# Building part of the MLP weight hi/lo splits with accumulating DMAs instead of Vector subtractions

A Trainium2 kernel in Tile, reviewed for correctness before it was run.

## The reference

~~~python
import math
import jax, jax.numpy as jnp
from jax import lax
import numpy as np
D_MODEL = 2048
BATCH = 1
SEQ = 256
DEPTH = 2
HEAD_DIM = 128
N_HEADS_A = D_MODEL // HEAD_DIM
N_HEADS_B = D_MODEL // HEAD_DIM
N_KV_GROUPS = 4
HEADS_PER_GROUP = N_HEADS_B // N_KV_GROUPS
D_FF = 4 * D_MODEL
N_A_LAYERS = DEPTH // 2
N_B_LAYERS = DEPTH - N_A_LAYERS
Q_BLOCK = 128
CMP_BLOCK = 32
CMP_STRIDE = 16
CMP_HIDDEN = 256
SEL_BLOCK = 64
N_SELECTED = 16
SEL_RATIO = SEL_BLOCK // CMP_STRIDE
WINDOW = 512
N_BUCKETS = 32
REL_MAX_DIST = 2048
ALPHA = (2.0 * DEPTH) ** 0.25
BETA = (8.0 * DEPTH) ** -0.25
LN_EPS = 1e-5
FORCED_SCORE = 1e4
NEG_BIG = -1e30
kernel_name = "yoco_fox_nsa_deepnorm_trunk"
def layer_norm(x, g, b):
    xf = x.astype(jnp.float32)
    mu = jnp.mean(xf, axis=-1, keepdims=True)
    var = jnp.mean(jnp.square(xf - mu), axis=-1, keepdims=True)
    y = (xf - mu) * lax.rsqrt(var + LN_EPS)
    return (y * g + b).astype(x.dtype)
def masked_softmax(logits, mask):
    logits = jnp.where(mask, logits, NEG_BIG)
    m = jnp.max(logits, axis=-1, keepdims=True)
    e = jnp.where(mask, jnp.exp(logits - m), 0.0)
    return e / jnp.maximum(jnp.sum(e, axis=-1, keepdims=True), 1e-30)
def rel_bucket(dist):
    n = jnp.maximum(dist, 0)
    exact = N_BUCKETS // 2
    nf = jnp.maximum(n, 1).astype(jnp.float32)
    large = exact + (jnp.log(nf / exact) / math.log(REL_MAX_DIST / exact) * (N_BUCKETS - exact)).astype(jnp.int32)
    large = jnp.minimum(large, N_BUCKETS - 1)
    return jnp.where(n < exact, n, large)
def sq_relu_mlp(x, w1, w2):
    return jnp.square(jax.nn.relu(x @ w1)) @ w2
def fox_attention(x, w_in, b_f, w_o):
    B, S, _ = x.shape
    H, dh = N_HEADS_A, HEAD_DIM
    proj = x @ w_in
    q = proj[..., :H * dh].reshape(B, S, H, dh).transpose(0, 2, 1, 3) * (dh ** -0.5)
    k = proj[..., H * dh:2 * H * dh].reshape(B, S, H, dh).transpose(0, 2, 1, 3)
    v = proj[..., 2 * H * dh:3 * H * dh].reshape(B, S, H, dh).transpose(0, 2, 1, 3)
    log_f = jax.nn.log_sigmoid((proj[..., 3 * H * dh:] + b_f).astype(jnp.float32))
    cum = jnp.cumsum(log_f, axis=1).transpose(0, 2, 1)
    key_pos = jnp.arange(S)
    def block(i):
        t0 = i * Q_BLOCK
        t = t0 + jnp.arange(Q_BLOCK)
        qb = lax.dynamic_slice_in_dim(q, t0, Q_BLOCK, axis=2)
        cb = lax.dynamic_slice_in_dim(cum, t0, Q_BLOCK, axis=2)
        logits = jnp.einsum('bhqd,bhkd->bhqk', qb, k).astype(jnp.float32) + (cb[..., :, None] - cum[..., None, :])
        p = masked_softmax(logits, key_pos[None, :] <= t[:, None])
        o = jnp.einsum('bhqk,bhkd->bqhd', p.astype(v.dtype), v)
        return o.reshape(B, Q_BLOCK, H * dh)
    out = lax.map(block, jnp.arange(S // Q_BLOCK))
    out = out.transpose(1, 0, 2, 3).reshape(B, S, H * dh)
    return out @ w_o
def compress_blocks(kv_raw, pos, w1, w2):
    B, G, S, dh = kv_raw.shape
    chunks = kv_raw.reshape(B, G, S // CMP_STRIDE, CMP_STRIDE, dh)
    blocks = jnp.concatenate([chunks[:, :, :-1], chunks[:, :, 1:]], axis=3) + pos
    flat = blocks.reshape(B, G, blocks.shape[2], CMP_BLOCK * dh)
    return jax.nn.gelu(flat @ w1) @ w2
def shared_kv(h, kv_w, cmp_pos_k, cmp_pos_v, cmp_k_w1, cmp_k_w2, cmp_v_w1, cmp_v_w2):
    B, S, _ = h.shape
    kv = (h @ kv_w).reshape(B, S, 6, N_KV_GROUPS, HEAD_DIM).transpose(2, 0, 3, 1, 4)
    k_cmp = compress_blocks(kv[0], cmp_pos_k, cmp_k_w1, cmp_k_w2)
    v_cmp = compress_blocks(kv[1], cmp_pos_v, cmp_v_w1, cmp_v_w2)
    return k_cmp, v_cmp, kv[2], kv[3], kv[4], kv[5]
def nsa_attention(x, w_in, w_o, rel_bias, k_cmp, v_cmp, k_sel, v_sel, k_win, v_win):
    B, S, _ = x.shape
    H, G, R, dh = N_HEADS_B, N_KV_GROUPS, HEADS_PER_GROUP, HEAD_DIM
    proj = x @ w_in
    q = proj[..., :H * dh].reshape(B, S, G, R, dh).transpose(0, 2, 3, 1, 4) * (dh ** -0.5)
    gates = jax.nn.sigmoid(proj[..., H * dh:].astype(jnp.float32)).reshape(B, S, H, 3).astype(x.dtype)
    n_cmp = k_cmp.shape[2]
    n_sel_blocks = S // SEL_BLOCK
    n_top = min(N_SELECTED, n_sel_blocks)
    table = rel_bias.T.reshape(G, R, N_BUCKETS)
    cmp_end = jnp.arange(n_cmp) * CMP_STRIDE + CMP_BLOCK - 1
    k_win_p = jnp.pad(k_win, ((0, 0), (0, 0), (WINDOW, 0), (0, 0)))
    v_win_p = jnp.pad(v_win, ((0, 0), (0, 0), (WINDOW, 0), (0, 0)))
    b_idx = jnp.arange(B)[:, None, None, None]
    g_idx = jnp.arange(G)[:, None, None, None][None]
    g_idx = g_idx.reshape(1, G, 1, 1)
    gi = jnp.arange(G).reshape(1, G, 1, 1, 1)
    ri = jnp.arange(R).reshape(1, 1, R, 1, 1)
    j_blk = jnp.arange(n_sel_blocks)
    def block(i):
        t0 = i * Q_BLOCK
        t = t0 + jnp.arange(Q_BLOCK)
        qb = lax.dynamic_slice_in_dim(q, t0, Q_BLOCK, axis=3)
        d_c = t[:, None] - cmp_end[None, :]
        lg = jnp.einsum('bgrqd,bgnd->bgrqn', qb, k_cmp).astype(jnp.float32) + table[:, :, rel_bucket(d_c)]
        p_cmp = masked_softmax(lg, d_c >= 0)
        o_cmp = jnp.einsum('bgrqn,bgnd->bgrqd', p_cmp.astype(v_cmp.dtype), v_cmp)
        imp = jnp.pad(jnp.sum(p_cmp, axis=2), ((0, 0), (0, 0), (0, 0), (1, 1)))
        imp_sel = imp[..., :-1].reshape(B, G, Q_BLOCK, n_sel_blocks, SEL_RATIO).sum(-1) + imp[..., SEL_RATIO::SEL_RATIO]
        blk_t = t // SEL_BLOCK
        forced = (j_blk[None, :] == 0) | (j_blk[None, :] == blk_t[:, None]) | (j_blk[None, :] == blk_t[:, None] - 1)
        valid = j_blk[None, :] <= blk_t[:, None]
        score = jnp.where(forced, FORCED_SCORE, jnp.where(valid, imp_sel, -1.0))
        _, top = lax.top_k(score, n_top)
        tok = (top[..., None] * SEL_BLOCK + jnp.arange(SEL_BLOCK)).reshape(B, G, Q_BLOCK, n_top * SEL_BLOCK)
        ks = k_sel[b_idx, g_idx, tok]
        vs = v_sel[b_idx, g_idx, tok]
        d_s = t[:, None] - tok
        lg = jnp.einsum('bgrqd,bgqld->bgrql', qb, ks).astype(jnp.float32) + table[gi, ri, rel_bucket(d_s)[:, :, None]]
        p = masked_softmax(lg, (d_s >= 0)[:, :, None])
        o_sel = jnp.einsum('bgrql,bgqld->bgrqd', p.astype(vs.dtype), vs)
        kw = lax.dynamic_slice_in_dim(k_win_p, t0, WINDOW + Q_BLOCK, axis=2)
        vw = lax.dynamic_slice_in_dim(v_win_p, t0, WINDOW + Q_BLOCK, axis=2)
        s = t0 - WINDOW + jnp.arange(WINDOW + Q_BLOCK)
        d_w = t[:, None] - s[None, :]
        mask_w = (s[None, :] >= 0) & (d_w >= 0) & (d_w < WINDOW)
        lg = jnp.einsum('bgrqd,bgkd->bgrqk', qb, kw).astype(jnp.float32) + table[:, :, rel_bucket(d_w)]
        p = masked_softmax(lg, mask_w)
        o_win = jnp.einsum('bgrqk,bgkd->bgrqd', p.astype(vw.dtype), vw)
        to_bqhd = lambda o: o.transpose(0, 3, 1, 2, 4).reshape(B, Q_BLOCK, H, dh)
        g = lax.dynamic_slice_in_dim(gates, t0, Q_BLOCK, axis=1)
        out = g[..., 0:1] * to_bqhd(o_cmp) + g[..., 1:2] * to_bqhd(o_sel) + g[..., 2:3] * to_bqhd(o_win)
        return out.reshape(B, Q_BLOCK, H * dh)
    out = lax.map(block, jnp.arange(S // Q_BLOCK))
    out = out.transpose(1, 0, 2, 3).reshape(B, S, H * dh)
    return out @ w_o
def setup_inputs(seed: int = 0) -> dict:
    key = jax.random.key(seed)
    ks = jax.random.split(key, 24)
    D, dh, G = D_MODEL, HEAD_DIM, N_KV_GROUPS
    nrm = lambda k, shape, scale: jax.random.normal(k, shape, jnp.float32) * scale
    x = nrm(ks[0], (BATCH, SEQ, D), 1.0)
    fox_w_in = jnp.concatenate([
        nrm(ks[1], (N_A_LAYERS, D, 2 * N_HEADS_A * dh), D ** -0.5),
        nrm(ks[2], (N_A_LAYERS, D, N_HEADS_A * dh), BETA * D ** -0.5),
        nrm(ks[3], (N_A_LAYERS, D, N_HEADS_A), D ** -0.5),
    ], axis=-1)
    fox_b_f = 2.0 + nrm(ks[4], (N_A_LAYERS, N_HEADS_A), 1.0)
    fox_w_o = nrm(ks[5], (N_A_LAYERS, D, D), BETA * D ** -0.5)
    nsa_w_in = nrm(ks[6], (N_B_LAYERS, D, N_HEADS_B * dh + 3 * N_HEADS_B), D ** -0.5)
    nsa_w_o = nrm(ks[7], (N_B_LAYERS, D, D), BETA * D ** -0.5)
    slot_scale = jnp.array([1.0, BETA, 1.0, BETA, 1.0, BETA], jnp.float32)[None, :, None]
    kv_w = (nrm(ks[8], (D, 6, G * dh), D ** -0.5) * slot_scale).reshape(D, 6 * G * dh)
    cmp_pos_k = nrm(ks[9], (CMP_BLOCK, dh), 0.1)
    cmp_pos_v = nrm(ks[10], (CMP_BLOCK, dh), 0.1)
    cmp_k_w1 = nrm(ks[11], (CMP_BLOCK * dh, CMP_HIDDEN), (CMP_BLOCK * dh) ** -0.5)
    cmp_k_w2 = nrm(ks[12], (CMP_HIDDEN, dh), CMP_HIDDEN ** -0.5)
    cmp_v_w1 = nrm(ks[13], (CMP_BLOCK * dh, CMP_HIDDEN), (CMP_BLOCK * dh) ** -0.5)
    cmp_v_w2 = nrm(ks[14], (CMP_HIDDEN, dh), CMP_HIDDEN ** -0.5)
    rel_bias = nrm(ks[15], (N_BUCKETS, N_HEADS_B), 0.5)
    mlp_w1 = nrm(ks[16], (DEPTH, D, D_FF), D ** -0.5)
    mlp_w2 = nrm(ks[17], (DEPTH, D_FF, D), BETA * D_FF ** -0.5)
    ln1_g = 1.0 + nrm(ks[18], (DEPTH, D), 0.02)
    ln1_b = nrm(ks[19], (DEPTH, D), 0.02)
    ln2_g = 1.0 + nrm(ks[20], (DEPTH, D), 0.02)
    ln2_b = nrm(ks[21], (DEPTH, D), 0.02)
    return {"x": x, "fox_w_in": fox_w_in, "fox_b_f": fox_b_f, "fox_w_o": fox_w_o,
            "nsa_w_in": nsa_w_in, "nsa_w_o": nsa_w_o, "kv_w": kv_w,
            "cmp_pos_k": cmp_pos_k, "cmp_pos_v": cmp_pos_v,
            "cmp_k_w1": cmp_k_w1, "cmp_k_w2": cmp_k_w2, "cmp_v_w1": cmp_v_w1, "cmp_v_w2": cmp_v_w2,
            "rel_bias": rel_bias, "mlp_w1": mlp_w1, "mlp_w2": mlp_w2,
            "ln1_g": ln1_g, "ln1_b": ln1_b, "ln2_g": ln2_g, "ln2_b": ln2_b}
def reference(x, fox_w_in, fox_b_f, fox_w_o, nsa_w_in, nsa_w_o, kv_w,
              cmp_pos_k, cmp_pos_v, cmp_k_w1, cmp_k_w2, cmp_v_w1, cmp_v_w2,
              rel_bias, mlp_w1, mlp_w2, ln1_g, ln1_b, ln2_g, ln2_b):
    h = x
    kv = None
    for layer in range(DEPTH):
        if layer < N_A_LAYERS:
            mix = fox_attention(h, fox_w_in[layer], fox_b_f[layer], fox_w_o[layer])
        else:
            b = layer - N_A_LAYERS
            mix = nsa_attention(h, nsa_w_in[b], nsa_w_o[b], rel_bias, *kv)
        h = layer_norm(ALPHA * h + mix, ln1_g[layer], ln1_b[layer])
        h = layer_norm(ALPHA * h + sq_relu_mlp(h, mlp_w1[layer], mlp_w2[layer]), ln2_g[layer], ln2_b[layer])
        if layer == N_A_LAYERS - 1:
            kv = shared_kv(h, kv_w, cmp_pos_k, cmp_pos_v, cmp_k_w1, cmp_k_w2, cmp_v_w1, cmp_v_w2)
    return h
_drawn_inputs = setup_inputs
def setup_inputs(seed=0):
    import zlib
    import numpy as np
    out = dict(_drawn_inputs(seed))
    spreads = {}
    factors = {'cmp_pos_k': 8.0,
     'cmp_pos_v': 5.593,
     'cmp_k_w1': 5.581,
     'cmp_k_w2': 5.666,
     'rel_bias': 3.939}
    for name, (base, spread) in spreads.items():
        noise = np.random.default_rng([zlib.crc32(name.encode()), seed]).standard_normal(out[name].shape)
        drawn = base * np.exp(spread * noise) if base else spread * noise
        out[name] = __import__('jax').numpy.asarray(drawn.astype(out[name].dtype))
    for name, factor in factors.items():
        out[name] = (out[name] * factor).astype(out[name].dtype)
    return out
~~~

## The kernel before

This version passed the check below.

~~~python
import math
from contextlib import ExitStack
import numpy as np
import concourse.bacc as bacc
import concourse.bass as bass
import concourse.tile as tile
from concourse import mybir
from concourse.bass_utils import run_bass_kernel_spmd
F32 = mybir.dt.float32
F32R = mybir.dt.float32r
AF = mybir.ActivationFunctionType
OP = mybir.AluOpType
AX = mybir.AxisListType
PSUM = bass.MemoryType.PSUM
DRAM = bass.MemoryType.DRAM
P = 128
S = 256
D = 2048
H = 16
G = 4
R = 4
DH = 128
KT = D // P
NB = 32
NC = 15
HALF = 1024
KW = 2 * S + 16
BAND = 96
LATE = 4
WARM = 14
ALPHA = (2.0 * 2) ** 0.25
EPS = 1e-5
SCALE = DH ** -0.5
BIG = 1e30
HUGE = 3e38
TINY = 1e-30
def buckets(dist):
    n = np.maximum(dist, 0)
    exact = NB // 2
    nf = np.maximum(n, 1).astype(np.float32)
    large = exact + (
        np.log(nf / np.float32(exact)) / np.float32(math.log(2048 / exact)) * np.float32(NB - exact)
    ).astype(np.int32)
    return np.where(n < exact, n, np.minimum(large, NB - 1))
def constants():
    i = np.arange(P)
    eye = np.eye(P, dtype=np.float32)
    upper = (i[:, None] <= i[None, :]).astype(np.float32)
    causal = np.where(i[None, :] > i[:, None], np.float32(BIG), np.float32(0))
    def stacked(n):
        a = np.zeros((P, n), np.float32)
        a[np.arange(2 * n), np.arange(2 * n) % n] = 1
        return a
    t = np.arange(S).reshape(2, P)
    d_c = t[:, :, None] - (16 * np.arange(NC) + 31)
    keep = (d_c >= 0).astype(np.float32).transpose(1, 0, 2).reshape(P, 2 * NC)
    cst = [eye, upper, np.ones((P, P), np.float32), np.zeros((P, P), np.float32), causal,
           stacked(60), stacked(48), stacked(16), keep]
    def onehot(*dists):
        a = np.zeros((99, len(dists[0])), np.float32)
        c = np.arange(len(dists[0]))
        for k, dist in enumerate(dists):
            ok = dist >= 0
            a[NB * k + buckets(dist)[ok], c[ok]] = -1
            a[96 + k, c[~ok]] = 1
        return a
    oh = [onehot(255 - np.arange(384))]
    for tb in range(2):
        oh += [onehot(*(d_c[tb, :, n + k] for k in range(3))) for n in range(0, NC, 3)]
    ahead = np.zeros((99, 3, H), np.float32)
    ahead[[96, 97, 98], [0, 1, 2]] = BIG
    oh.append(ahead.reshape(99, 3 * H))
    return np.ascontiguousarray(np.concatenate(cst, 1)), np.ascontiguousarray(np.concatenate(oh, 1))
CST_W = {"eye": 128, "upper": 128, "ones": 128, "zeros": 128, "causal": 128,
         "s60": 60, "s48": 48, "s16": 16, "keep": 30}
def fox_nsa_trunk(nc, tc, i, out):
    with ExitStack() as ctx:
        _trunk(nc, tc, i, out, ctx)
def _trunk(nc, tc, i, out, ctx):
    pool = lambda name, bufs, **kw: ctx.enter_context(tc.tile_pool(name=name, bufs=bufs, **kw))
    cp = pool("cp", 1)
    wp = pool("wp", 3)
    ap = pool("ap", 8)
    sp = pool("sp", 2)
    ps_acc = pool("ps_acc", 4, space=PSUM)
    ps_lg = pool("ps_lg", 2, space=PSUM)
    ps_pt = pool("ps_pt", 2, space=PSUM)
    dr = pool("dr", 1, space=DRAM)
    mm = nc.tensor.matmul
    queue = []
    def load(dst, src):
        queue.append(nc.sync.dma_start(dst, src).ins)
    def fill_split(hi, lo, src):
        nc.scalar.copy(hi, src)
        nc.vector.tensor_sub(lo, src, hi.bitcast(F32))
    def raw_tile():
        return wp.tile([P, HALF], F32, tag="raw", name="raw", bufs=4)
    def wload(src, k, pool=wp, bufs=5, pieces=1):
        raw = raw_tile()
        w = pool.tile([P, 2, HALF], F32R, tag="whl", name="whl", bufs=bufs)
        n = HALF // pieces
        for s in (slice(a, a + n) for a in range(0, HALF, n)):
            load(raw[:, s], src[k][:, s])
            fill_split(w[:, 0, s], w[:, 1, s], raw[:, s])
        return w
    def act_chunk():
        return ap.tile([P, 4, 2, S], F32R, tag="act", name="act")
    def acc_tile():
        return ps_acc.tile([P, 512], F32, tag="acc", name="acc")
    def pt_tile():
        return ps_pt.tile([P, 512], F32, tag="pt", name="pt")
    def ws_many(srcs, acts, accs, half=None):
        for kt in range(KT) if half is None else range(8 * half, 8 * half + 8):
            if kt % 8 == 0:
                ws = [wload(src, kt // 8) for src in srcs]
            a = acts[kt // 4][:, kt % 4]
            s = slice(kt % 8 * P, (kt % 8 + 1) * P)
            last = kt == KT - 1
            for w, acc in zip(ws, accs):
                wide = lambda: mm(acc, w[:, 0, s], a, start=kt == 0, stop=last)
                low = lambda: mm(acc[:, :S], w[:, 1, s], a[:, 0, :], start=False, stop=False)
                if last:
                    low(), wide()
                else:
                    wide(), low()
    def ws_stream(srcs, acts, use, together=1):
        j = 0
        while j < len(srcs):
            n = together if j == 0 else 1
            accs = [acc_tile() for _ in range(n)]
            ws_many(srcs[j:j + n], acts, accs)
            for k, acc in enumerate(accs):
                use(j + k, acc)
            j += n
    def xs_mm(acc, act, kt, t, w, first, last):
        s = slice(kt % 2 * 512, (kt % 2 + 1) * 512)
        xh, xl = (act[:, kt, k, t * P:(t + 1) * P] for k in range(2))
        for n, (l, r) in enumerate(((xh, 0), (xh, 1), (xl, 0))):
            mm(acc, l, w[:, r, s], start=first and n == 0, stop=last and n == 2)
    def xs_part(src, act, accs, first, last, pieces=1):
        ws = [wload(src, k, pieces=pieces if k == 0 else 1) for k in range(2)]
        for kt in range(4):
            for t in range(2):
                xs_mm(accs[t], act, kt, t, ws[kt // 2], first and kt == 0, last and kt == 3)
    def merge(dst, acc, scale=1.0):
        t = sp.tile([P, S], F32, tag="mt", name="mt")
        nc.scalar.activation(t, acc[:, S:], AF.Copy, scale=scale)
        if scale == 1.0:
            nc.vector.tensor_add(dst, acc[:, :S], t)
        else:
            nc.vector.scalar_tensor_tensor(dst, acc[:, :S], scale, t, op0=OP.mult, op1=OP.add)
    def narrow(src, n, acts, st, dst):
        raw = wp.tile([P, KT, n], F32, tag="raw", name="nraw", bufs=4)
        load(raw, src)
        w = wp.tile([P, KT, 2, n], F32R, tag="whl", name="nw", bufs=5)
        fill_split(w[:, :, 0, :], w[:, :, 1, :], raw)
        acc = acc_tile()
        for kt in range(KT):
            mm(acc[:2 * n, :], w[:, kt], acts[kt // 4][:, kt % 4], start=kt == 0, stop=kt == KT - 1)
        sb = sp.tile([P, 512], F32, tag="nsb", name="nsb", bufs=1)
        nc.scalar.copy(sb[:2 * n], acc[:2 * n])
        def end():
            fin = pt_tile()
            for t in range(2):
                for k in range(2):
                    c = k * S + t * P
                    mm(fin[:, t * n:(t + 1) * n], sb[:2 * n, c:c + P], st[:2 * n], start=k == 0, stop=k == 1)
            nc.vector.tensor_copy(dst, fin[:, :2 * n].rearrange("p (t n) -> p t n", t=2))
        return end
    h = cp.tile([P, 2, D], F32, name="h")
    stats = cp.tile([P, 2, 4, nc.vector.BN_STATS_DIM], F32, name="stats")
    cst = cp.tile([P, sum(CST_W.values())], F32, name="cst")
    C, o = {}, 0
    for k, n in CST_W.items():
        C[k] = cst[:, o:o + n]
        o += n
    eye = C["eye"]
    upone = cst[:, 128:384]
    mask256 = cst[:, 384:640]
    def hcols(t, n):
        return h[:, t, n * 512:(n + 1) * 512]
    def out_proj(src, acts, first, ln=None, two=False, between=()):
        between = list(between)
        def step():
            if between:
                between.pop(0)()
        def done(n, t, acc):
            if first:
                nc.vector.scalar_tensor_tensor(hcols(t, n), hcols(t, n), ALPHA, acc, op0=OP.mult, op1=OP.add)
            else:
                nc.vector.tensor_add(hcols(t, n), hcols(t, n), acc)
            if ln:
                nc.vector.bn_stats(stats[:, t, n, :], hcols(t, n))
        def one(n, accs, kcs):
            for kc in kcs:
                xs_part(src[n, kc], acts[kc], accs[n], kc == 0, kc == 3)
                step()
        def ended(n, accs):
            for t in range(2):
                done(n, t, accs[n][t])
        accs = {}
        for n in range(3 if ln else 4):
            accs[n] = [acc_tile(), acc_tile()]
            if two and n == 0:
                one(0, accs, range(3))
            elif two and n == 1:
                one(1, accs, range(3))
                for k in range(2):
                    one(k, accs, (3,))
                    ended(k, accs)
            else:
                one(n, accs, range(4))
                ended(n, accs)
        def end(late, meanwhile=None):
            ln.gains(late)
            accs = [acc_tile(), acc_tile()]
            ahead = 8 - LATE
            for k in range(ahead):
                w = wload(src[3, k // 2], k % 2)
                for kt in range(2 * (k % 2), 2 * (k % 2) + 2):
                    for t in range(2):
                        xs_mm(accs[t], acts[k // 2], kt, t, w, k == 0 and kt == 0, False)
            ws = [wload(src[3, k // 2], k % 2, late, LATE) for k in range(ahead, 8)]
            for t in range(2):
                for kt in range(2 * ahead, KT):
                    xs_mm(accs[t], acts[kt // 4], kt % 4, t, ws[kt // 2 - ahead], False, kt == KT - 1)
                done(3, t, accs[t])
                last = ln.scalars(t)
                if t == 0:
                    for c in ln.early:
                        ln.columns(0, c)
                elif not ln.final:
                    ln.gained(1, 0)
            after = None
            if meanwhile:
                after = meanwhile()
            elif not ln.final:
                warm(WARM, ws[0][:, 0, :P], ws[0][:, 0, :512])
            with tc.issue_after(last):
                for t, c in ln.rest:
                    ln.columns(t, c)
                if after:
                    after()
        return end
    class Norm:
        def __init__(self, li, use, final=False):
            self.li, self.use, self.sc, self.had, self.final = li, use, {}, set(), final
            self.early = (2, 3, 0, 1) if final else (0,)
            self.rest = ((1, 3), (1, 0), (1, 1), (1, 2)) if final else (
                (1, 0), (0, 1), (1, 1), (0, 2), (1, 2), (0, 3), (1, 3))
        def scalars(self, t):
            mv = sp.tile([P, 6], F32, tag="mv", name="mv")
            nc.vector.bn_aggr(mv[:, 0:2], stats[:, t].rearrange("p c s -> p (c s)"))
            mean, var, v, y, a, rstd = (mv[:, k:k + 1] for k in range(6))
            nc.vector.tensor_scalar_add(v, var, EPS)
            nc.scalar.activation(a, v, AF.Sqrt)
            nc.vector.reciprocal(y, a)
            nc.vector.scalar_tensor_tensor(a, y, v, y, op0=OP.mult, op1=OP.mult)
            nc.vector.tensor_scalar(a, a, -0.5, 1.5, op0=OP.mult, op1=OP.add)
            end = nc.vector.tensor_mul(rstd, y, a)
            if self.final:
                end = nc.vector.scalar_tensor_tensor(a, mean, -1.0, rstd, op0=OP.mult, op1=OP.mult)
            self.sc[t] = mean, rstd, a
            return end.ins
        def gains(self, pool):
            self.gb = []
            for name in ("lng", "lnb"):
                x = pool.tile([P, D], F32, name=name, bufs=1)
                load(x, i[name][self.li:self.li + 1, :].to_broadcast([P, D]))
                self.gb.append(x)
        def pieces(self, t, c):
            n = 512 if self.final else 256
            return [[x[:, a:a + n] for x in (h[:, t], *self.gb)] for a in range(c * 512, (c + 1) * 512, n)]
        def gained(self, t, c):
            self.had.add((t, c))
            for hs, g, _ in self.pieces(t, c):
                nc.vector.scalar_tensor_tensor(hs, hs, self.sc[t][0], g, op0=OP.subtract, op1=OP.mult)
        def columns(self, t, c):
            mean, rstd, nmr = self.sc[t]
            if self.final and (c == 3 or (t, c) == (0, 2)):
                hs, g, b = (x[:, c * 512:(c + 1) * 512] for x in (h[:, t], *self.gb))
                nc.scalar.activation(hs, hs, AF.Identity, bias=nmr, scale=rstd)
                nc.gpsimd.tensor_mul(hs, hs, g)
                nc.gpsimd.tensor_add(hs, hs, b)
                if t == 0:
                    self.use(t, c)
                return
            if (t, c) not in self.had:
                self.gained(t, c)
            for hs, _, b in self.pieces(t, c):
                nc.vector.scalar_tensor_tensor(hs, hs, rstd, b, op0=OP.mult, op1=OP.add)
            self.use(t, c)
            if self.final and (t, c) == self.rest[-1]:
                self.use(1, 3)
    def transposer(cs):
        def use(t, c):
            if not cs:
                cs.extend(act_chunk() for _ in range(4))
            tp = pt_tile()
            for k in range(4):
                f = c * 512 + k * P
                nc.tensor.transpose(tp[:, k * P:(k + 1) * P], h[:, t, f:f + P], eye)
            for k in (0, 2):
                hi, lo = (cs[c][:, k:k + 2, n, t * P:(t + 1) * P] for n in range(2))
                fill_split(hi, lo, tp[:, k * P:(k + 2) * P].rearrange("p (k t) -> p k t", k=2))
        return use
    def to_output(t, c):
        load(out[t * P:(t + 1) * P, c * 512:(c + 1) * 512], hcols(t, c))
    def mlp(layer, acts, ln):
        for q in range(4):
            hid = []
            def use(j, acc):
                if j % 4 == 0:
                    hid.append(act_chunk())
                u = sp.tile([P, S], F32, tag="mu", name="mu")
                merge(u, acc)
                nc.vector.scalar_tensor_tensor(u, u, 0.0, u, op0=OP.max, op1=OP.mult)
                fill_split(hid[-1][:, j % 4, 0, :], hid[-1][:, j % 4, 1, :], u)
            ws_stream([i["w1"][layer, q * 16 + j] for j in range(16)], acts, use, 3 if q == 0 else 1)
            end = out_proj(i["w2"][layer, q], hid, q == 0, ln if q == 3 else None)
        with tc.tile_pool(name="late", bufs=2) as late:
            end(late)
    def exp_rows(E, L, m, sums):
        nc.scalar.activation(E, L, AF.Exp, bias=m, scale=-1.0, accum_out=sums)
    def logits_min(L, lg, bm, m):
        nc.vector.tensor_tensor_reduce(L, lg, bm, 1.0, HUGE, OP.add, OP.min, m)
    bfb = cp.tile([P, H], F32, name="bfb")
    fz = cp.tile([P, 2, H], F32, name="fz")
    lf = cp.tile([P, 2, H], F32, name="lf")
    cum = cp.tile([P, 2, H], F32, name="cum")
    c_dram = dr.tile([H, S], F32, name="c_dram")
    r_dram = dr.tile([H, 384], F32, name="r_dram")
    b_dram = dr.tile([H, P, S], F32, name="b_dram")
    cb = cp.tile([P, 2, NC, H], F32, name="cb")
    def warm(n, lhs, rhs):
        idle = ps_lg.tile([P, 512], F32, tag="lg", name="idle")
        for k in range(n):
            mm(idle, lhs, rhs, start=True, stop=True)
    blank = sp.tile([P, 512], F32, tag="nsb", name="blank", bufs=1)
    nc.vector.memset(blank, 0.0)
    warm(3, blank[:, :P], blank)
    xs = []
    def load_x(q):
        raw = raw_tile()
        c = act_chunk()
        n = 2 if q == 0 else 4
        for k in range(0, 4, n):
            part = raw[:, k * S:(k + n) * S]
            load(part, i["xT"][q][:, k * S:(k + n) * S])
            fill_split(c[:, k:k + n, 0, :], c[:, k:k + n, 1, :], part.rearrange("p (k t) -> p k t", k=n))
        xs.append(c)
    def forget_gates():
        f = sp.tile([P, 5, 2, H], F32, name="f", bufs=1)
        e, s1, s2, q8, mz = (f[:, k] for k in range(5))
        for t in range(2):
            nc.vector.tensor_add(fz[:, t], fz[:, t], bfb)
        nc.vector.scalar_tensor_tensor(e, fz, -1.0, fz, op0=OP.mult, op1=OP.max)
        nc.scalar.activation(e, e, AF.Exp, scale=-1.0)
        nc.vector.tensor_scalar_min(mz, fz, 0.0)
        nc.vector.tensor_scalar_add(s1, e, 2.0)
        nc.vector.reciprocal(s1, s1)
        nc.vector.tensor_mul(s1, e, s1)
        nc.vector.tensor_mul(s2, s1, s1)
        nc.vector.tensor_scalar_mul(q8, s2, 1.0 / 17)
        for n in (15, 13, 11, 9, 7, 5, 3):
            nc.vector.scalar_tensor_tensor(q8, q8, 1.0 / n, s2, op0=OP.add, op1=OP.mult)
        nc.vector.scalar_tensor_tensor(q8, q8, 1.0, s1, op0=OP.add, op1=OP.mult)
        nc.vector.scalar_tensor_tensor(lf, q8, -2.0, mz, op0=OP.mult, op1=OP.add)
    def gate_sums():
        cum_ps = pt_tile()
        mm(cum_ps[:, :H], C["upper"], lf[:, 0], start=True, stop=True)
        mm(cum_ps[:, H:2 * H], C["ones"], lf[:, 0], start=True, stop=False)
        mm(cum_ps[:, H:2 * H], C["upper"], lf[:, 1], start=False, stop=True)
        nc.vector.tensor_copy(cum, cum_ps[:, :2 * H].rearrange("p (t h) -> p t h", t=2))
        cr_ps = pt_tile()
        mm(cr_ps[:H, :S], lf[:, 0], upone, start=True, stop=False)
        mm(cr_ps[:H, P:S], lf[:, 1], C["upper"], start=False, stop=True)
        cr_sb = sp.tile([H, S], F32, name="cr", bufs=1)
        nc.vector.tensor_copy(cr_sb, cr_ps[:H, :S])
        nc.gpsimd.dma_start(c_dram, cr_sb)
    with tc.tile_pool(name="fp", bufs=2) as fp:
        oc = []
        st = {}
        def group_bias(hg):
            bc = fp.tile([P, R, S], F32, tag="bc", name="bc", bufs=1)
            nc.gpsimd.dma_start(bc, bass.AP(tensor=c_dram.tensor, offset=c_dram.offset + hg * R * S,
                                            ap=[[0, P], [S, R], [1, S]]))
            bm = fp.tile([P, R, 384], F32, tag="bm", name="bm")
            for r in range(R):
                hd = hg * R + r
                nc.vector.scalar_tensor_tensor(bm[:, r, :P], bc[:, r, :P], cum[:, 0, hd:hd + 1],
                                               mask256[:, P:], op0=OP.subtract, op1=OP.add)
                nc.vector.scalar_tensor_tensor(bm[:, r, P:], bc[:, r, :], cum[:, 1, hd:hd + 1],
                                               mask256, op0=OP.subtract, op1=OP.add)
            return bm
        def project(name, hd, sc):
            acc = acc_tile()
            ws_many([i[name][hd]], xs, [acc])
            x = fp.tile([P, S], F32, tag=name, name=name)
            merge(x, acc, sc)
            return x
        def scores(hd, qT, kT, bm, v):
            def go():
                lg = ps_lg.tile([P, 512], F32, tag="lg", name="lg")
                mm(lg[:, :P], qT[:, :P], kT[:, :P], start=True, stop=True)
                mm(lg[:, P:384], qT[:, P:], kT, start=True, stop=True)
                L = fp.tile([P, 384], F32, tag="L", name="L")
                E = fp.tile([P, 384], F32, tag="E", name="E")
                sm = fp.tile([P, 3, 2], F32, tag="sm", name="sm")
                for t, s in ((0, slice(0, P)), (1, slice(P, 384))):
                    logits_min(L[:, s], lg[:, s], bm[:, hd % R, s], sm[:, 0, t:t + 1])
                    exp_rows(E[:, s], L[:, s], sm[:, 0, t:t + 1], sm[:, 1, t:t + 1])
                nc.vector.tensor_scalar_max(sm[:, 1, :], sm[:, 1, :], TINY)
                nc.vector.reciprocal(sm[:, 2, :], sm[:, 1, :])
                for t, s in ((0, slice(0, P)), (1, slice(P, 384))):
                    nc.vector.tensor_scalar_mul(E[:, s], E[:, s], sm[:, 2, t:t + 1])
                st[hd] = E, v
            return go
        def turn(hd):
            def go():
                E, v = st[hd]
                pt = pt_tile()
                for b in range(3):
                    nc.tensor.transpose(pt[:, b * P:(b + 1) * P], E[:, b * P:(b + 1) * P], eye)
                PT = fp.tile([P, 384], F32, tag="PT", name="PT")
                nc.scalar.copy(PT, pt[:, :384])
                st[hd] = PT, v
            return go
        def weigh(hd):
            def go():
                PT, v = st[hd]
                r = hd % R
                if r == 0:
                    oc.append(act_chunk())
                o_ps = pt_tile()
                hs = slice(r * P, (r + 1) * P)
                mm(o_ps[:, :S], v[:, 0, hs], PT[:, :S], start=True, stop=False)
                mm(o_ps[:, P:S], v[:, 1, hs], PT[:, S:], start=False, stop=True)
                fill_split(oc[-1][:, r, 0, :], oc[-1][:, r, 1, :], o_ps[:, :S])
            return go
        todo = {}
        def at(step, go):
            todo.setdefault(step, []).append(go)
        def run(step):
            for go in todo.pop(step, ()):
                go()
        n = 0
        for hg in range(G):
            accs = [acc_tile(), acc_tile()]
            for kc in range(4):
                if hg == 0:
                    load_x(kc)
                if hg == 0 and kc == 3:
                    gates_end = narrow(i["ff"], H, xs, C["s16"], fz)
                xs_part(i["fv"][hg, kc], xs[kc], accs, kc == 0, kc == 3, 2 if hg == kc == 0 else 1)
            v = fp.tile([P, 2, 512], F32, tag="v", name="v")
            for t in range(2):
                nc.scalar.copy(v[:, t, :], accs[t])
            if hg == 0:
                load(cst, i["cst"])
                load(bfb, i["bf"].to_broadcast([P, H]))
                gates_end()
                forget_gates()
            elif hg == 2:
                with tc.issue_after(queue[-1]):
                    for t in range(2):
                        load(h[:, t, :], i["x"][t * P:(t + 1) * P, :])
            if hg:
                bm = group_bias(hg)
            for r in range(R):
                hd = hg * R + r
                qT = project("fq", hd, -SCALE)
                if hd == 0:
                    gate_sums()
                    bm = group_bias(0)
                run(n)
                kT = project("fk", hd, 1.0)
                run(n + 1)
                later = 3 if hg == 0 else 2
                at(n + later, scores(hd, qT, kT, bm, v))
                at(n + later + 1, turn(hd))
                at(n + later + 2, weigh(hd))
                n += 2
        xs = []
        end = out_proj(i["fo"], oc, True, Norm(0, transposer(xs)), True, [lambda k=k: run(k) for k in range(n, n + 3)])
    with tc.tile_pool(name="late", bufs=2) as late:
        oh = late.tile([99, 384 + 1280 + 48], F32, name="oh", bufs=1)
        load(oh, i["oh"])
        rel3 = oh[:, 1664:]
        for k in range(3):
            nc.gpsimd.dma_start(rel3[NB * k:NB * (k + 1), k * H:(k + 1) * H], i["rel"])
        def tables():
            r_ps = ps_lg.tile([P, 512], F32, tag="lg", name="rps")
            mm(r_ps[:H, :384], rel3[:, :H], oh[:, :384], start=True, stop=True)
            cb_ps = ps_lg.tile([P, 512], F32, tag="lg", name="cbps")
            for k in range(10):
                mm(cb_ps[:, k * 48:(k + 1) * 48], oh[:, 384 + k * P:384 + (k + 1) * P], rel3, start=True, stop=True)
            def keep_them():
                r_sb = late.tile([H, 384], F32, name="row", bufs=1)
                nc.scalar.copy(r_sb, r_ps[:H, :384])
                nc.gpsimd.dma_start(r_dram, r_sb)
                nc.gpsimd.dma_start(b_dram, bass.AP(tensor=r_dram.tensor, offset=r_dram.offset + 127,
                                                    ap=[[384, H], [-1, P], [1, S]]))
                nc.scalar.copy(cb.rearrange("p a b c -> p (a b c)"), cb_ps[:, :480])
            return keep_them
        end(late, tables)
    acts, xs = xs, []
    mlp(0, acts, Norm(1, transposer(xs)))
    with tc.tile_pool(name="np", bufs=2) as np_:
        cpos = np_.tile([P, 2, NB], F32, name="cpos", bufs=1)
        nc.gpsimd.dma_start(cpos, i["cpos"])
        cw2 = np_.tile([P, 2, 2, P], F32, name="cw2", bufs=1)
        nc.gpsimd.dma_start(cw2, i["cw2"])
        gate = np_.tile([P, 2, 3 * H], F32, name="gate", bufs=1)
        kT = np_.tile([P, G, 2, KW], F32R, name="kT", bufs=1)
        kcT = np_.tile([P, G, NC], F32, name="kcT", bufs=1)
        vhl = np_.tile([P, 2, 2, 512], F32R, name="vhl", bufs=1)
        v1 = np_.tile([P, 2, 512], F32, name="v1", bufs=1)
        vc = np_.tile([BAND, G, P], F32R, name="vc", bufs=1)
        wide = [np_.tile([P, 2, BAND], F32, name="wide%d" % k, bufs=1) for k in range(2)]
        for t in wide:
            nc.vector.memset(t, 0.0)
        nc.scalar.copy(kT[:, :, :, S + NC:S + 16], C["zeros"][:, :2 * G].rearrange("p (g n) -> p g n", n=2)[:, :, :, None])
        def bands(t):
            return bass.AP(tensor=t.tensor, offset=t.offset, ap=[*[list(x) for x in t.ap[:-1]], [32, 3], [1, NC]])
        raws = ap.tile([P, 2, G, S], F32, tag="act", name="rawT")
        def use_raw(j, acc):
            merge(raws[:, j // G, j % G, :], acc)
        ws_stream([i["kvT"][s, g] for s in range(2) for g in range(G)], xs, use_raw, 3)
        gates_end = narrow(i["ng"], 3 * H, xs, C["s48"], gate)
        def windows(s):
            t = ap.tile([P, NB, 60], F32, tag="act", name="win")
            src = raws[:, s]
            a = src.ap[0]
            nc.vector.tensor_tensor(
                t.rearrange("p l (g n) -> p l g n", g=G),
                bass.AP(tensor=src.tensor, offset=src.offset, ap=[list(a), [1, NB], [S, G], [16, NC]]),
                cpos[:, s, :, None, None].to_broadcast([P, NB, G, NC]), OP.add)
            two = []
            for k in range(2):
                x = ap.tile([P, 16, 2, 60], F32R, tag="act", name="winhl")
                fill_split(x[:, :, 0, :], x[:, :, 1, :], t[:, 16 * k:16 * k + 16])
                two.append(x)
            return two
        stat = []
        def use_k(j, acc):
            x = np_.tile([P, S], F32, tag="q", name="k")
            merge(x, acc)
            s, g = j // G, j % G
            views = []
            for n in range(2):
                t = kT[:, g, n]
                views.append(bass.AP(tensor=t.tensor, offset=t.offset + s * P, ap=[list(t.ap[0]), [S + 16, 2], [1, P]]))
            fill_split(*views, x.rearrange("p (k t) -> p k t", k=2))
            if j == 0:
                gates_end()
                nc.vector.tensor_scalar(gate, gate, -1.0, 80.0, op0=OP.mult, op1=OP.min)
                nc.scalar.activation(gate, gate, AF.Exp)
                nc.vector.tensor_scalar_add(gate, gate, 1.0)
                nc.vector.reciprocal(gate, gate)
            if j in (1, 4):
                stat.append(windows(j // 4))
        ws_stream([i["kvT"][2 + s, g] for s in range(2) for g in range(G)], xs, use_k)
        def compress(s):
            acc = acc_tile()
            for j in range(4):
                for l8 in range(8):
                    if l8 % 4 == 0:
                        w = wload(i["cw1"][s, j], l8 // 4)
                    l = 8 * j + l8
                    mm(acc[:120, :], stat[s][l // 16][:, l % 16], w[:, :, l8 % 4 * 256:(l8 % 4 + 1) * 256],
                       start=l == 0, stop=l == NB - 1)
            sb = sp.tile([P, 512], F32, tag="nsb", name="nsb", bufs=1)
            nc.scalar.copy(sb[:120], acc[:120])
            x = np_.tile([P, 2, 60], F32, tag="gx", name="gx", bufs=1)
            if s == 1:
                xw = sp.tile([P, 2, G, BAND], F32, tag="nsb", name="xw", bufs=1)
            def hidden():
                hid = pt_tile()
                for n in range(2):
                    for k in range(2):
                        c = k * S + n * P
                        mm(hid[:, n * 60:(n + 1) * 60], sb[:120, c:c + P], C["s60"][:120], start=k == 0, stop=k == 1)
                u = np_.tile([P, 2, 60], F32, tag="gu", name="gu", bufs=1)
                nc.vector.tensor_copy(x, hid[:, :120].rearrange("p (n m) -> p n m", n=2))
                nc.vector.tensor_mul(u, x, x)
                nc.vector.tensor_scalar(u, u, 0.044715, 1.0, op0=OP.mult, op1=OP.add)
                nc.vector.tensor_mul(u, u, x)
                nc.scalar.activation(u, u, AF.Tanh, scale=math.sqrt(2 / math.pi))
                nc.vector.tensor_scalar(u, u, 1.0, 0.5, op0=OP.add, op1=OP.mult)
                if s == 0:
                    nc.vector.tensor_mul(x, x, u)
                else:
                    nc.vector.memset(xw, 0.0)
                    for n in range(2):
                        a, b = (y[:, n].rearrange("p (g n) -> p g n", g=G)[:, :, None, :].to_broadcast([P, G, 3, NC])
                                for y in (x, u))
                        nc.vector.tensor_mul(bands(xw[:, n]), a, b)
            def end():
                fin = pt_tile()
                if s == 0:
                    for n in range(2):
                        mm(fin[:, :60], cw2[:, s, n, :], x[:, n, :], start=n == 0, stop=n == 1)
                    src = fin[:, :60].rearrange("p (g n) -> p g n", g=G)
                    nc.vector.tensor_copy(kcT, src)
                    fill_split(kT[:, :, 0, S:S + NC], kT[:, :, 1, S:S + NC], src)
                else:
                    for g in range(G):
                        for n in range(2):
                            mm(fin[:BAND, g * P:(g + 1) * P], xw[:, n, g], cw2[:, s, n, :], start=n == 0, stop=n == 1)
                    src = fin[:BAND].rearrange("n (g d) -> n g d", g=G)
                    nc.scalar.copy(vc, src)
                    nc.vector.tensor_sub(vc[64:], src[64:], vc[64:].bitcast(F32))
            return hidden, end
        def plain_v(s, steps=()):
            accs = [acc_tile(), acc_tile()]
            for kc in range(4):
                xs_part(i["kvN"][s, kc], xs[kc], accs, kc == 0, kc == 3)
                if kc < len(steps):
                    steps[kc]()
            fill_split(vhl[:, s, 0, :], vhl[:, s, 1, :], accs[0])
            nc.scalar.copy(v1[:, s, :], accs[1])
        plain_v(0, compress(0))
        cmp_v = compress(1)
        plain_v(1, cmp_v)
        oc = []
        st = {}
        todo = {}
        keep = C["keep"].rearrange("p (t n) -> p t n", t=2)
        def group_table(g):
            bm = np_.tile([P, R, S], F32, tag="nbm", name="nbm", bufs=1)
            nc.gpsimd.dma_start(bm, b_dram[g * R:(g + 1) * R].rearrange("r p k -> p r k"))
            return bm
        def scores(hd, qT, bm):
            g, r = hd // R, hd % R
            def go():
                qhl = np_.tile([P, 2, S], F32R, tag="qhl", name="qhl", bufs=1)
                fill_split(qhl[:, 0, :], qhl[:, 1, :], qT)
                la = ps_lg.tile([P, 512], F32, tag="lg", name="lg")
                lb = ps_lg.tile([P, 512], F32, tag="lg", name="lg")
                for n, (x, y) in enumerate(((0, 0), (0, 1), (1, 0))):
                    mm(la[:, :S + 16], qhl[:, x, :P], kT[:, g, y, :S + 16], start=n == 0, stop=n == 2)
                for n, (x, y) in enumerate(((0, 0), (0, 1), (1, 0))):
                    t = kT[:, g, y]
                    keys = bass.AP(tensor=t.tensor, offset=t.offset, ap=[list(t.ap[0]), [S + 16, 2], [1, S]])
                    mm(lb, qhl[:, x, P:], keys, start=n == 0, stop=n == 2)
                mm(la[:, S + 16:S + 16 + NC], qT[:, P:], kcT[:, g, :], start=True, stop=True)
                E = np_.tile([P, 2, 384], F32, tag="E", name="E")
                lc = np_.tile([P, 2, NC], F32, tag="lc", name="lc")
                sm = np_.tile([P, 3, 3, 2], F32, tag="sm", name="sm")
                mn, su, co = (sm[:, k] for k in range(3))
                for s in range(2):
                    logits_min(E[:, s, :P], la[:, s * P:(s + 1) * P], bm[:, r, P:], mn[:, s + 1, 0:1])
                    exp_rows(E[:, s, :P], E[:, s, :P], mn[:, s + 1, 0:1], su[:, s + 1, 0:1])
                nc.vector.tensor_tensor(lc, la[:, S:S + 32].rearrange("p (t n) -> p t n", t=2)[:, :, :NC],
                                        cb[:, :, :, hd], OP.add)
                nc.vector.tensor_reduce(mn[:, 0, :], lc, axis=AX.X, op=OP.min)
                nc.vector.tensor_sub(lc, lc, mn[:, 0, :, None].to_broadcast([P, 2, NC]))
                nc.scalar.activation(lc, lc, AF.Exp, scale=-1.0)
                nc.vector.tensor_mul(lc, lc, keep)
                nc.vector.tensor_reduce(su[:, 0, :], lc, axis=AX.X, op=OP.add)
                for s in range(2):
                    two = lambda x: x.rearrange("p (k n) -> p k n", k=2)
                    logits_min(two(E[:, s, P:]), two(lb)[:, :, s * P:(s + 1) * P], two(bm[:, r, :]), mn[:, s + 1, 1:2])
                    exp_rows(E[:, s, P:], E[:, s, P:], mn[:, s + 1, 1:2], su[:, s + 1, 1:2])
                nc.vector.tensor_scalar_max(su, su, TINY)
                nc.vector.reciprocal(co, su)
                nc.vector.tensor_mul(co, co, gate[:, :, hd * 3:hd * 3 + 3].rearrange("p t n -> p n t"))
                wd = wide[hd % 2]
                nc.vector.tensor_mul(bands(wd), lc[:, :, None, :].to_broadcast([P, 2, 3, NC]),
                                     co[:, 0, :, None, None].to_broadcast([P, 2, 3, NC]))
                for s in range(2):
                    nc.vector.tensor_scalar_mul(E[:, s, :P], E[:, s, :P], co[:, s + 1, 0:1])
                    nc.vector.tensor_scalar_mul(E[:, s, P:], E[:, s, P:], co[:, s + 1, 1:2])
                st[hd] = E, wd
            return go
        def turn(hd):
            def go():
                E, wd = st[hd]
                PT = np_.tile([P, 2, 2, S], F32R, tag="PT", name="PT", bufs=1)
                PT1 = np_.tile([P, 2, P], F32, tag="PT1", name="PT1", bufs=1)
                pc = np_.tile([BAND, S], F32R, tag="pc", name="pc", bufs=1)
                pts = []
                for s in range(2):
                    pt = pt_tile()
                    for b in range(3):
                        nc.tensor.transpose(pt[:, b * P:(b + 1) * P], E[:, s, b * P:(b + 1) * P], eye)
                    nc.tensor.transpose(pt[:BAND, 384:], wd[:, s, :], eye)
                    fill_split(PT[:, s, 0, :], PT[:, s, 1, :], pt[:, :S])
                    nc.scalar.copy(PT1[:, s, :], pt[:, S:384])
                    cs = slice(s * P, (s + 1) * P)
                    nc.scalar.copy(pc[:, cs], pt[:BAND, 384:])
                    nc.vector.tensor_sub(pc[32:64, cs], pt[32:64, 384:], pc[32:64, cs].bitcast(F32))
                st[hd] = PT, PT1, pc
            return go
        def weigh(hd):
            g, r = hd // R, hd % R
            def go():
                PT, PT1, pc = st[hd]
                if r == 0:
                    oc.append(act_chunk())
                o_ps = pt_tile()
                gs = slice(g * P, (g + 1) * P)
                mm(o_ps[:, :S], vc[:, g, :], pc, start=True, stop=False)
                for s in range(2):
                    for x, y in ((0, 0), (0, 1), (1, 0)):
                        mm(o_ps[:, :S], vhl[:, s, x, gs], PT[:, s, y, :], start=False, stop=False)
                    mm(o_ps[:, P:S], v1[:, s, gs], PT1[:, s, :], start=False, stop=s == 1)
                fill_split(oc[-1][:, r, 0, :], oc[-1][:, r, 1, :], o_ps[:, :S])
            return go
        n = 0
        for hd in range(H):
            if hd % R == 0:
                bm = group_table(hd // R)
            acc = acc_tile()
            ws_many([i["nq"][hd]], xs, [acc], 0)
            run(n)
            ws_many([i["nq"][hd]], xs, [acc], 1)
            run(n + 1)
            qT = np_.tile([P, S], F32, tag="q", name="q")
            merge(qT, acc, -SCALE)
            at(n + 2, scores(hd, qT, bm))
            at(n + 4, turn(hd))
            at(n + 5, weigh(hd))
            n += 2
        acts = []
        end = out_proj(i["no"], oc, True, Norm(2, transposer(acts)), True, [lambda k=k: run(k) for k in range(n, n + 4)])
    with tc.tile_pool(name="late", bufs=2) as late:
        end(late)
    mlp(1, acts, Norm(3, to_output, True))
def laid_out(a):
    def cols(w):
        k, n = w.shape
        return w.reshape(2, k // P // 2, P, n // P, P).transpose(3, 0, 2, 1, 4).reshape(n // P, 2, P, HALF)
    def rows(w):
        k, n = w.shape
        return w.reshape(k // 512, 2, 2, P, n // 512, 512).transpose(4, 0, 1, 3, 2, 5).reshape(
            n // 512, k // 512, 2, P, HALF)
    def thin(w):
        k, n = w.shape
        return w.reshape(k // P, P, n).transpose(1, 0, 2)
    x = a["x"][0]
    fw = a["fox_w_in"][0]
    nw = a["nsa_w_in"][0]
    kv = a["kv_w"].reshape(D, 6, 512)
    cst, oh = constants()
    ln_g = np.stack([a["ln1_g"][0], a["ln2_g"][0], a["ln1_g"][1], a["ln2_g"][1]])
    ln_b = np.stack([a["ln1_b"][0], a["ln2_b"][0], a["ln1_b"][1], a["ln2_b"][1]])
    d = {
        "x": x,
        "xT": x.T.reshape(4, 4, P, S).transpose(0, 2, 1, 3).reshape(4, P, HALF),
        "fq": cols(fw[:, :D]),
        "fk": cols(fw[:, D:2 * D]),
        "fv": rows(fw[:, 2 * D:3 * D]),
        "ff": thin(fw[:, 3 * D:]),
        "bf": a["fox_b_f"],
        "fo": rows(a["fox_w_o"][0]),
        "w1": np.stack([cols(w) for w in a["mlp_w1"]]),
        "w2": np.stack([np.stack([rows(w[q * D:(q + 1) * D]) for q in range(4)]) for w in a["mlp_w2"]]),
        "kvT": np.stack([cols(kv[:, s]) for s in (0, 1, 2, 4)]),
        "kvN": np.stack([rows(kv[:, s])[0] for s in (3, 5)]),
        "nq": cols(nw[:, :D]),
        "ng": thin(nw[:, D:]),
        "no": rows(a["nsa_w_o"][0]),
        "cw1": np.stack([
            w.reshape(4, 2, 4, P, 256).transpose(0, 1, 3, 2, 4).reshape(4, 2, P, HALF)
            for w in (a["cmp_k_w1"], a["cmp_v_w1"])]),
        "cw2": np.stack([w.reshape(2, P, P) for w in (a["cmp_k_w2"], a["cmp_v_w2"])]).transpose(2, 0, 1, 3),
        "cpos": np.stack([a["cmp_pos_k"].T, a["cmp_pos_v"].T]).transpose(1, 0, 2),
        "rel": a["rel_bias"],
        "lng": ln_g,
        "lnb": ln_b,
        "cst": cst,
        "oh": oh,
    }
    return {k: np.ascontiguousarray(v) for k, v in d.items()}
def kernel(**inputs):
    arrays = laid_out({k: np.asarray(v) for k, v in inputs.items()})
    nc = bacc.Bacc("TRN2", target_bir_lowering=False, num_devices=1)
    aps = {k: nc.dram_tensor("in_" + k, v.shape, F32, kind="ExternalInput").ap() for k, v in arrays.items()}
    out = nc.dram_tensor("out_0", (S, D), F32, kind="ExternalOutput").ap()
    with tile.TileContext(nc) as tc:
        fox_nsa_trunk(nc, tc, aps, out)
    r = run_bass_kernel_spmd(nc, [{"in_" + k: v for k, v in arrays.items()}], core_ids=[0])
    return r.results[0]["out_0"].reshape(1, S, D)
~~~

## The change

The kernel splits each fp32 weight tile that `wload` loads into a rounded float32r high part and a float32r remainder, and the Vector engine computes each remainder. The change moves a share of that work in the two MLP layers elsewhere. ScalarE writes the high part and its negation, and a GpSimd-issued DMA with `accum_op=OP.add` adds the original weight on top, leaving the remainder in place. The second operand comes from the SBUF staging tile for `w1` and straight from DRAM for `w2`, and only some tiles take the new path so that the load is spread over the engines.

~~~diff
--- before.py
+++ after.py
@@ -102,18 +102,26 @@
         for s in (slice(a, a + n) for a in range(0, HALF, n)):
             load(raw[:, s], src[k][:, s])
             fill_split(w[:, 0, s], w[:, 1, s], raw[:, s])
         return w
+    def wload_added(src, k, far):
+        raw = raw_tile()
+        w = wp.tile([P, 2, HALF], F32R, tag="whl", name="whl", bufs=5)
+        load(raw, src[k])
+        nc.scalar.copy(w[:, 0, :], raw)
+        nc.scalar.mul(w[:, 1, :], raw, -1.0)
+        nc.gpsimd.dma_start(w[:, 1, :], src[k] if far else raw, accum_op=OP.add)
+        return w
     def act_chunk():
         return ap.tile([P, 4, 2, S], F32R, tag="act", name="act")
     def acc_tile():
         return ps_acc.tile([P, 512], F32, tag="acc", name="acc")
     def pt_tile():
         return ps_pt.tile([P, 512], F32, tag="pt", name="pt")
-    def ws_many(srcs, acts, accs, half=None):
+    def ws_many(srcs, acts, accs, half=None, added=False):
         for kt in range(KT) if half is None else range(8 * half, 8 * half + 8):
             if kt % 8 == 0:
-                ws = [wload(src, kt // 8) for src in srcs]
+                ws = [wload_added(src, 1, False) if added and kt else wload(src, kt // 8) for src in srcs]
             a = acts[kt // 4][:, kt % 4]
             s = slice(kt % 8 * P, (kt % 8 + 1) * P)
             last = kt == KT - 1
             for w, acc in zip(ws, accs):
@@ -122,24 +130,24 @@
                 if last:
                     low(), wide()
                 else:
                     wide(), low()
-    def ws_stream(srcs, acts, use, together=1):
+    def ws_stream(srcs, acts, use, together=1, added=False):
         j = 0
         while j < len(srcs):
             n = together if j == 0 else 1
             accs = [acc_tile() for _ in range(n)]
-            ws_many(srcs[j:j + n], acts, accs)
+            ws_many(srcs[j:j + n], acts, accs, added=added and j >= together)
             for k, acc in enumerate(accs):
                 use(j + k, acc)
             j += n
     def xs_mm(acc, act, kt, t, w, first, last):
         s = slice(kt % 2 * 512, (kt % 2 + 1) * 512)
         xh, xl = (act[:, kt, k, t * P:(t + 1) * P] for k in range(2))
         for n, (l, r) in enumerate(((xh, 0), (xh, 1), (xl, 0))):
             mm(acc, l, w[:, r, s], start=first and n == 0, stop=last and n == 2)
-    def xs_part(src, act, accs, first, last, pieces=1):
-        ws = [wload(src, k, pieces=pieces if k == 0 else 1) for k in range(2)]
+    def xs_part(src, act, accs, first, last, pieces=1, added=False):
+        ws = [wload_added(src, k, True) if added and k else wload(src, k, pieces=pieces if k == 0 else 1) for k in range(2)]
         for kt in range(4):
             for t in range(2):
                 xs_mm(accs[t], act, kt, t, ws[kt // 2], first and kt == 0, last and kt == 3)
     def merge(dst, acc, scale=1.0):
@@ -178,9 +186,9 @@
     upone = cst[:, 128:384]
     mask256 = cst[:, 384:640]
     def hcols(t, n):
         return h[:, t, n * 512:(n + 1) * 512]
-    def out_proj(src, acts, first, ln=None, two=False, between=()):
+    def out_proj(src, acts, first, ln=None, two=False, between=(), added=False):
         between = list(between)
         def step():
             if between:
                 between.pop(0)()
@@ -192,9 +200,9 @@
             if ln:
                 nc.vector.bn_stats(stats[:, t, n, :], hcols(t, n))
         def one(n, accs, kcs):
             for kc in kcs:
-                xs_part(src[n, kc], acts[kc], accs[n], kc == 0, kc == 3)
+                xs_part(src[n, kc], acts[kc], accs[n], kc == 0, kc == 3, added=added and kc % 2 == 1)
                 step()
         def ended(n, accs):
             for t in range(2):
                 done(n, t, accs[n][t])
@@ -315,10 +323,10 @@
                 u = sp.tile([P, S], F32, tag="mu", name="mu")
                 merge(u, acc)
                 nc.vector.scalar_tensor_tensor(u, u, 0.0, u, op0=OP.max, op1=OP.mult)
                 fill_split(hid[-1][:, j % 4, 0, :], hid[-1][:, j % 4, 1, :], u)
-            ws_stream([i["w1"][layer, q * 16 + j] for j in range(16)], acts, use, 3 if q == 0 else 1)
-            end = out_proj(i["w2"][layer, q], hid, q == 0, ln if q == 3 else None)
+            ws_stream([i["w1"][layer, q * 16 + j] for j in range(16)], acts, use, 3 if q == 0 else 1, True)
+            end = out_proj(i["w2"][layer, q], hid, q == 0, ln if q == 3 else None, added=True)
         with tc.tile_pool(name="late", bufs=2) as late:
             end(late)
     def exp_rows(E, L, m, sums):
         nc.scalar.activation(E, L, AF.Exp, bias=m, scale=-1.0, accum_out=sums)
~~~

## The check

The check is the build for the chip, then a run in the instruction-level simulator with its race detector on. The run must end, and the outputs must be finite and agree with the reference within bounds. The ways it can end:

A. it passes
B. a data race: two accesses to the same memory (SBUF, PSUM or DRAM) that nothing orders, a PSUM bank conflict among them
C. a semaphore race: a wait that different increments can meet, or an increment or clear that is not ordered with a wait and can change what the wait sees
D. deadlock or hang: instructions wait on each other for ever, whether the build finds the cycle, the simulator stops, or the run times out
E. NaN or inf turns up in an output or on the way
F. wrong values: finite, but they differ from the reference by more than the check allows
G. a read of memory that was never written or still holds another tile's data, or an access out of bounds
H. the build refuses the kernel: no space, an operand or instruction that the hardware rules do not allow, or a check of the builder such as low-precision accumulation
I. the chip stops the program with an error

## The review, before the run

**Order inside `wload_added`.** The low half `w[:, 1, :]` has two writers. `nc.scalar.mul(w[:, 1, :], raw, -1.0)` comes first, then the accumulating `nc.gpsimd.dma_start(w[:, 1, :], ...)`. Both cover the same 1024 columns on 128 partitions, so Tile sees a write after a write and makes the DMA wait for ScalarE. The `low` matmul, or `xs_mm` with `r == 1`, reads the same region and waits for the DMA as its last writer. The high half has one writer, `nc.scalar.copy(w[:, 0, :], raw)`. No element is named twice, and no second DMA touches the tile.

**Staging tile.** With `far=False`, `raw` gains a third reader, the GpSimd DMA. Tile releases the slot only after all accessors, so the next `load` into one of the four `raw` slots waits for it. With `far=True` the DMA reads an input tensor that nothing writes.

**Slots.** `raw` has 4 buffers and `whl` has 5, unchanged. In the new path `raw` and `w` are first written in the same relative order as in `wload`. A near DMA needs its own `raw` and `w`, both already held, and takes no further slot. The three-stream start of `q == 0` stays on `wload`, because `added and j >= together` is false at `j == 0`. No hold-and-wait cycle appears.

**GpSimd queue and semaphores.** Every added DMA owns a live `whl` slot, so at most five are in flight. A DMA eight places later can write only after the earlier slot was released by matmuls that waited on the earlier DMA. The `b_dram` write stays pending for its reader across `mlp(0)`, so later DMAs may reuse its semaphore lane. Tile must order that reuse, as it already does for the long-lived `h` loads on the sync queue. The GpSimd arithmetic of the final norm follows all added DMAs in data order.

**Indices.** In `ws_many`, `wload_added(src, 1, False) if added and kt` runs only when `kt % 8 == 0`, so `kt == 8` and piece 1 is correct. In `xs_part` the path is taken for `k == 1` only, and `src[k]` is `[P, HALF]`, as in `wload`. In `out_proj`, `kc % 2 == 1` selects chunks 1 and 3. The deferred last column block in `end` still uses `wload`. Rows are 1024 elements, within the 2048-element accumulate limit that the Trainium skill's "DMA: Bandwidth & Descriptors" page gives.

**PSUM.** Matmul order and start flags do not change. Added tiles never carry `start=True`.

**Numerics, the least trusted place.** ScalarE rounds `raw` to `hi`, and rounding is symmetric in sign, so the multiplied copy is exactly `-hi`. The sum `-hi + raw` is exact in fp32 and is the same remainder that `tensor_sub(lo, src, hi.bitcast(F32))` produced.

The open point is the float32 source against the float32r destination. The skill's DMA page counts a float32r destination as a cast and allows both cast and accumulate on the GpSimd path, but does not state how they combine.
- If the add runs in fp32 and the result is rounded, values match the old kernel.
- If the source were rounded first, `hi - hi = 0` would drop the remainder of about half of `w1` and a little under a quarter of `w2`. That could break a tight bound.
- A builder rule against accumulating into float32r, or against casting while accumulating, would refuse the program.

Accumulating in fp32 before the store is the natural behaviour. The selective use, with one near and one far source, reads like tuning of a mechanism that already builds.

**Uninitialised reads.** The accumulate reads only bytes that `scalar.mul` has just written in full.

Chances: A 0.62, B 0.04, C 0.03, D 0.03, E 0.01, F 0.12, G 0.01, H 0.13, I 0.01.

Forecast: A

## The result

The version passed the check. It also gave the right result on a Trainium2 chip.

## Why

The change keeps each MLP weight as a high part plus a remainder. It changes who computes the remainder for some tiles: `wload_added` has ScalarE write `-hi` and a GpSimd DMA add the original weight.

**Two writers of the low half.** The risky pair is `nc.scalar.mul(w[:, 1, :], raw, -1.0)` and `nc.gpsimd.dma_start(w[:, 1, :], src[k] if far else raw, accum_op=OP.add)`. The Trainium skill's page "DMA: Bandwidth & Descriptors" says that an accumulating DMA reads its destination, writes it later, and that nothing holds the bytes in between. Both instructions name the same region of one pool tile, so Tile orders the DMA after the ScalarE write. The low matmuls read parts of that region, and so wait for the DMA. Only one DMA ever writes those bytes during the tile's life. Had the two lines been swapped, the DMA would have added onto bytes not yet written for this tile, and the multiply would then have overwritten the sum (not run).

**Staging and slots.** A near DMA is one more reader of `raw`, so the slot goes back only after that read. The new path writes `raw` first and `w` second, as `wload` does, against the same 4 and 5 buffers, so no new hold-and-wait order arises. A far DMA reads a DRAM input that nothing writes.

**Engine.** The same page ties both accumulation and dtype cast to the GpSimd queue, and counts a float32r destination as a cast. Issuing on `nc.gpsimd` meets both conditions. The build accepted the pair of features together, and that was one part of the open question; the rounding of the sum was the other. The same line on `nc.sync` would break that rule (not run).

**Pieces and start flags.** `wload_added(src, 1, False) if added and kt` is evaluated only where `kt % 8 == 0`. With `KT` equal to 16, that leaves kt = 8, whose piece is 1, so the constant is right. It would be wrong for a larger `KT`. In `xs_part` the new path needs k = 1, which serves kt = 2 and 3. In both cases `start` belongs to kt = 0, on an ordinary tile, so no accumulation group opens on an added tile.

**Numbers.** `copy` and `mul` round the same input into float32r tiles, so if that rounding is symmetric in sign, the low half starts as exactly `-hi`. If the DMA then adds the full weight in fp32 and rounds only the sum, the result is the remainder that `tensor_sub` gave. The float32r output of `mul` matters: an unrounded `-raw` would sum to zero and drop the remainder (not run).

The share affected is large. For `w1`, one layer adds one of two pieces for 13 + 3 × 15 = 58 of 64 column blocks, which is 58 of 128 pieces. For `w2` it is 30 of 128 pieces, because the last column block of the last quarter goes through `end`.

**What is not settled.** The run agreed within bounds, and the bounds are not printed. A low half that came out as zero in these tiles would leave an error of the size of float32r rounding. No run shows whether the check would notice that. The pass therefore shows that the result is good enough, not that the remainder matches the old one bit for bit. No run isolates the near source from the far one either.

## On a chip

A simulator pass leaves open how the real DMA datapath combines an fp32 source with a float32r destination under accumulation, since the skill's DMA page allows both features on the GpSimd queue but does not give the rounding of the two together. Here the chip run also gave the right result, but nothing shown compares the low halves bit for bit.

## The review in hindsight

The forecast was right. The step that decided it was "Tile sees a write after a write and makes the DMA wait for ScalarE", together with the matching wait of the low matmuls on the DMA. The sign-symmetry argument carried one part of the numerics, the starting value `-hi`.

There is one real weakness. The accumulate-with-cast question, though it kept 0.12 for wrong values and 0.13 for a refused build, was leaned towards a pass by "Accumulating in fp32 before the store is the natural behaviour" and by "reads like tuning of a mechanism that already builds". Neither is a line of code or a stated rule, and selective use proves nothing about legality. The result shows that the build accepts the DMA and that the values stay within bounds. It does not confirm the claim of fp32 accumulation, because the bounds are not printed and no run shows whether a dropped remainder in those tiles would exceed them.

## What to carry to other kernels

When a DMA accumulates into on-chip memory, list every writer and reader of any of those bytes and find what orders each one before or after the DMA, because the DMA's read and write are not held together. Check that the issuing queue supports every feature the transfer uses, dtype cast included. When a remainder is rebuilt as a negated rounded copy plus the original, confirm that both copies are rounded to the same dtype and that the added source is the full-precision value. A pass within bounds does not prove that the small part survived.
